# A change to a kernel

A Trainium2 kernel in raw Bass for eight cores. Each change is traced through the code before it is run; then its result is given, and at the end why.

## The inputs

From the reference program:

~~~python
D_MODEL = 2048
BATCH = 1
SEQ = 8192
DEPTH = 1
DEC_BATCH = 128
DEC_SEQ = 8
PAST_LEN = 8192
HEAD_DIM = 64
N_Q_HEADS = 16
N_KV_HEADS = 4
GROUP = N_Q_HEADS // N_KV_HEADS
ATTN_WIDTH = N_Q_HEADS * HEAD_DIM
KV_WIDTH = N_KV_HEADS * HEAD_DIM
WINDOW = 128
BLOCK = 128
CONV_CH = D_MODEL // 2
CONV_WIDTH = 31
D_FF = 256 * (-(-8 * D_MODEL // (3 * 256)))
ROPE_THETA = 10000.0
LN_EPS = 1e-5
ALPHA = (2 * DEPTH) ** 0.25
BETA = (8 * DEPTH) ** -0.25
ATTN_SCALE = HEAD_DIM ** -0.5
NEG = -1e30
N_IN = ATTN_WIDTH + 2 * KV_WIDTH + 2 * CONV_CH + 2 * D_MODEL
SPLITS = tuple(np.cumsum([ATTN_WIDTH, KV_WIDTH, KV_WIDTH, CONV_CH, CONV_CH, D_MODEL]).tolist())
def setup_inputs(seed: int = 0) -> dict:
    key = jax.random.key(seed)
    ks = jax.random.split(key, 26)
    nbuf = min(WINDOW, PAST_LEN)
    f32 = jnp.float32
    def nrm(k, shape, scale):
        return jax.random.normal(k, shape, f32) * scale
    return {
        "x_prompt": nrm(ks[0], (BATCH, SEQ, D_MODEL), 1.0),
        "x_sample": nrm(ks[1], (DEC_BATCH, DEC_SEQ, D_MODEL), 1.0),
        "c_prompt": nrm(ks[2], (BATCH, D_MODEL), 1.0),
        "c_sample": nrm(ks[3], (DEC_BATCH, D_MODEL), 1.0),
        "cache_k_win": nrm(ks[4], (DEPTH, DEC_BATCH, nbuf, N_KV_HEADS, HEAD_DIM), 1.0),
        "cache_v_win": nrm(ks[5], (DEPTH, DEC_BATCH, nbuf, N_KV_HEADS, HEAD_DIM), 1.0),
        "state_conv": nrm(ks[6], (DEPTH, DEC_BATCH, CONV_WIDTH - 1, CONV_CH), 0.5),
        "w_ada": nrm(ks[7], (DEPTH, D_MODEL, 6 * D_MODEL), 0.5 * D_MODEL ** -0.5),
        "b_ada": nrm(ks[8], (DEPTH, 6 * D_MODEL), 0.1),
        "w_in": nrm(ks[9], (DEPTH, D_MODEL, N_IN), D_MODEL ** -0.5),
        "attn_sinks": nrm(ks[10], (DEPTH, N_Q_HEADS), 0.5),
        "w_dw": nrm(ks[11], (DEPTH, CONV_WIDTH, CONV_CH), CONV_WIDTH ** -0.5),
        "b_dw": nrm(ks[12], (DEPTH, CONV_CH), 0.01),
        "cn_gain": 1.0 + nrm(ks[13], (DEPTH, CONV_CH), 0.01),
        "cn_bias": nrm(ks[14], (DEPTH, CONV_CH), 0.01),
        "w_br_attn": nrm(ks[15], (DEPTH, ATTN_WIDTH, D_MODEL), BETA * ATTN_WIDTH ** -0.5),
        "w_br_conv": nrm(ks[16], (DEPTH, CONV_CH, D_MODEL), BETA * CONV_CH ** -0.5),
        "w_out": nrm(ks[17], (DEPTH, D_MODEL, D_MODEL), BETA * D_MODEL ** -0.5),
        "ln1_gain": 1.0 + nrm(ks[18], (DEPTH, D_MODEL), 0.01),
        "ln1_bias": nrm(ks[19], (DEPTH, D_MODEL), 0.01),
        "w_ffn_gate": nrm(ks[20], (DEPTH, D_MODEL, D_FF), D_MODEL ** -0.5),
        "w_ffn_up": nrm(ks[21], (DEPTH, D_MODEL, D_FF), D_MODEL ** -0.5),
        "w_ffn_down": nrm(ks[22], (DEPTH, D_FF, D_MODEL), BETA * D_FF ** -0.5),
        "ln2_gain": 1.0 + nrm(ks[23], (DEPTH, D_MODEL), 0.01),
        "ln2_bias": nrm(ks[24], (DEPTH, D_MODEL), 0.01),
    }
~~~

## The kernel

This version passes the check below. Parts that the changes do not touch are left out, as marked.

~~~python
import numpy as np
from contextlib import ExitStack
import concourse.bass as bass
import concourse.mybir as mybir
from concourse.bass_utils import run_bass_kernel_spmd
F32 = mybir.dt.float32
BF16 = mybir.dt.bfloat16
AF = mybir.ActivationFunctionType
ALU = mybir.AluOpType
AX = mybir.AxisListType
D = 2048
NCORE = 8
ALPHA = 2.0 ** 0.25
EPS = 1e-5
# ... lines 15 to 21 stand in the diff
FT = [(0, 16), (16, 32), (32, 44)]
TILES = [8, 0, 1, 2, 3, 4, 5, 6, 7]
ALL = (0, 1, 2, 3, 4, 5, 6, 7)
ATT = [("s", n, 0) for n in range(4)] + [("p", b, i) for b in range(8) for i in range(4)]
NU = len(ATT)
def start_order():
    out, t = [], 0
    for k in range(16):
        out.append(("ada", k % 2, k // 2))
        while t < 10 and (t + 1) * 16 <= (k + 1) * 10:
# ... lines 32 to 49 stand in the diff
        out.append(("br", j))
        if j + 3 < 16:
            out.append(("gate", j + 3))
    return out
def ffn_units(th):
    lo, hi = FT[th]
    if th == 1:
        return [(j, c) for j in range(lo, hi) for c in range(3)]
    if th == 2:
        return [(j, c) for j in range(lo, hi - 2) for c in range(3)] + [(j, c) for c in range(3) for j in (hi - 2, hi - 1)]
    return [(0, 0), (0, 1), "T7", (1, 0), (1, 1), "T8", (0, 2), (1, 2)] + [(j, c) for j in range(2, hi) for c in range(3)]
# ... lines 61 to 67 stand in the diff
            out.append(("gate", j))
        elif j % 2 == 0:
# ... lines 70 to 78 left out
class Flag:
    def __init__(self, sem, at):
        self.sem, self.at, self.n = sem, at, 0
    def up(self, ins, key=None):
        ins.then_inc(self.sem, 1)
        self.n += 1
        if key is not None:
            self.at[key] = self.n
    def note(self, key):
        self.at[key] = self.n
class Landed:
    def __init__(self, sem, at):
        self.sem, self.at, self.n = sem, at, 0
    def up(self, ins, key=None):
        ins.then_inc(self.sem, 16)
        self.n += 16
        if key is not None:
            self.at[key] = self.n
    def note(self, key):
        self.at[key] = self.n
class Lane:
    def __init__(self, e, flag, final):
        self.e, self.flag, self.final, self.seen = e, flag, final, {}
    def wait_ge(self, flag, key):
        value = flag.at[key] if self.final else flag.at.get(key, 0)
        if value > self.seen.get(id(flag), 0):
            self.seen[id(flag)] = value
            self.e.wait_ge(flag.sem, value)
# ... lines 107 to 109 left out
    def go(self, ins, key=None):
        self.flag.up(ins, key)
    def step(self, ins, key=None):
        if self.flag.n > 0:
            ins._wait_ge(self.flag.sem, self.flag.n)
        self.flag.up(ins, key)
def emit(nc, at, bank, final):
    def din(name, shape):
        return nc.dram_tensor(name, list(shape), F32, kind="ExternalInput").ap()
    def dout(name, shape):
        return nc.dram_tensor(name, list(shape), F32, kind="ExternalOutput").ap()
    def dtmp(name, shape):
        return nc.dram_tensor(name, list(shape), F32, kind="Internal").ap()
# ... lines 123 to 129 stand in the diff
    stconv = din("stconv", [16, 30, 1024])
    w1 = din("w1", [14, 128, 4096])
    wgt = din("wgt", [16, 128, 4096])
    wbr = din("wbr", [8, 128, 4096])
    wo = din("wo", [8, 128, 4096])
# ... lines 135 to 142 stand in the diff
    lngb = din("lngb", [4, D])
    ropec = din("ropec", [128, 1280])
    ropes = din("ropes", [128, 1280])
    flagd = din("flagd", [128, 1])
    identd = din("identd", [128, 128])
# ... lines 148 to 157 left out
    modD = dtmp("modD", [2, 17, D])
    x1D = dtmp("x1D", [9, 128, D])
    with ExitStack() as st:
        def flag(name):
            return Flag(st.enter_context(nc.semaphore(name)), at.setdefault(name, {}))
        def landed(name):
            return Landed(st.enter_context(nc.semaphore(name)), at.setdefault(name, {}))
        def place(name, shape, dt, off):
            return nc.alloc_sbuf_tensor_at(name, list(shape), dt, offset=off)
        pe_done, act_done, dve_done = flag("pe_done"), flag("act_done"), flag("dve_done")
        ring_in = [landed(f"ring{i}_in") for i in range(NRING)]
        wo_in = {k: landed(f"wo{k}_in") for k in (0, 1, 2, 4, 5)}
        dx_in, du_in, dv_in = landed("dx_in"), landed("du_in"), landed("dv_in")
# ... lines 171 to 186 stand in the diff
        QO = UT + 40960
        GLU = QO + 18432
# ... lines 189 to 195 stand in the diff
        YO = UT + 126976
        RING = YO + 36864
        cur = [M0]
        def small(name, shape, dt=F32):
            size = int(np.prod(shape[1:])) * (4 if dt == F32 else 2)
            t = place(name, shape, dt, cur[0])
            cur[0] += -(-size // 32) * 32
            assert cur[0] <= TAB
            return t
        identb = small("identb", [128, 128], BF16)
        onesf = small("onesf", [128, 128])
        csT = small("csT", [128, 16, 17], BF16)
# ... lines 208 to 214 stand in the diff
        nsink = small("nsink", [128, 5, 4])
        flg = small("flg", [128, 1])
# ... lines 217 to 219 left out
        rstd0 = small("rstd0", [128, 2])
        nmr0 = small("nmr0", [128, 2])
# ... lines 222 to 229 stand in the diff
        uT = place("uT", [128, 16, 1280], BF16, UT)
        qT = place("qT", [128, 8, 1152], BF16, QO)
# ... lines 232 to 238 stand in the diff
        ysq = place("ysq", [128, 3, 384], F32, RO + 4608)
# ... lines 240 to 242 left out
        diag = place("diag", [128, 31, 128], BF16, DG)
# ... lines 244 to 246 left out
        P = [place(f"P{i}", [128, 4, 256], BF16, TM + 2048 * i) for i in range(2)]
        PT = place("PT", [128, 4, 2, 128], BF16, TM + 4096)
        Ob = place("Ob", [128, 256], BF16, TM + 6144)
# ... lines 250 to 252 left out
        xs = [place(f"xs{i}", [128, D], F32, YO + 8192 * i) for i in range(2)]
# ... lines 254 to 261 stand in the diff
        convT = place("convT", [128, 8, 1152], BF16, GLU)
# ... lines 263 to 286 left out
        def pool_program(e):
# ... lines 288 to 318 left out
            for key in ORDER:
# ... lines 320 to 331 left out
                if key == ("glu", 0):
                    mask_in.up(e.dma_start(out=mk[:], in_=maskd.rearrange("p (k c) -> p k c", c=256)))
# ... lines 334 to 342 stand in the diff
                    pool.wait_ge(act_done, ("convT", 2, 7))
                    for k in range(3):
                        wo_in[k].up(e.dma_start(out=woR[k][:], in_=wo[k]), "all")
                if key == ("gu", 36):
                    pool.wait_ge(pe_done, ("down", 1))
                    dx_in.up(e.dma_start(out=dxR[:], in_=w5[16]), "all")
# ... lines 349 to 355 stand in the diff
                    sp.wait_ge(xs_in[t % 2], t - 2)
                xs_in[t % 2].up(e.dma_start(out=xs[t % 2][:], in_=xin[t]), t)
                if t == 1:
                    const_in.up(e.dma_start(out=flg[:], in_=flagd))
# ... lines 360 to 372 stand in the diff
            sp.wait_ge(dve_done, "kf")
# ... lines 374 to 388 stand in the diff
            for t in range(8):
                gs_in.up(e.dma_start(out=g1s[t * 16:(t + 1) * 16, :], in_=modD[0, 1:17, :]), "all")
            sp.wait_ge(wo_in[5], "all")
            lng_in.up(e.dma_start(out=gain1[:], in_=lngb[0:1, :].broadcast_to([128, D])), "gain")
            sp.wait_ge(pe_done, ("br", 15))
            gp_in.up(e.dma_start(out=g1p[:], in_=modD[0, 0:1, :].broadcast_to([128, D])), "all")
            xres_in[1].up(e.dma_start(out=XS[1][:], in_=xin[TILES[1] + 1]), 1)
            sp.wait_ge(lng_in, "gain")
            lng_in.up(e.dma_start(out=bias1[:], in_=lngb[1:2, :].broadcast_to([128, D])), "all")
            xres_in[2].up(e.dma_start(out=XS[2][:], in_=xin[TILES[2] + 1]), 2)
            for p in range(9):
                sp.wait_ge(dve_done, ("x1", p))
                x1_out[p % 3].up(e.dma_start(out=x1D[TILES[p]], in_=XS[p % 3][:]), p)
                if p + 3 < 9:
                    sp.wait_ge(act_done, ("z1", p))
                    sp.wait_ge(x1_out[p % 3], p)
                    xres_in[p % 3].up(e.dma_start(out=XS[p % 3][:], in_=xin[TILES[p + 3] + 1]), p + 3)
            sp.wait_ge(act_done, ("z1", 8))
            sp.wait_ge(pe_done, ("T1", 8))
            for k in range(3):
                sp.wait_ge(x1_out[k], 6 + k)
            sp.wait_ge(pe_done, ("gu", 4))
# ... lines 411 to 413 left out
            for t in range(9):
                sp.wait_ge(pe_done, ("gu", 5 + t))
                xr_in[t].up(e.dma_start(out=XR[:, t, :], in_=x1D[t]), "all")
            sp.wait_ge(pe_done, ("gu", 20))
# ... lines 418 to 420 left out
            sp.wait_ge(pe_done, ("gu", 43))
            sp.wait_ge(ring_in[SLOT[("dl", 5)] % NRING], SLOT[("dl", 5)])
# ... lines 423 to 435 left out
        def pe_program(e):
            pe = Lane(e, pe_done, final)
            cursor, holder = {}, {}
            def take(u, among=ALL):
# ... lines 440 to 442 left out
                if b in holder:
                    for reader in (act_done, dve_done):
                        if ("free", holder[b]) in reader.at:
                            pe.wait_ge(reader, ("free", holder[b]))
# ... lines 447 to 455 left out
            def slot(*key):
                n = SLOT[key]
                pe.wait_ge(ring_in[n % NRING], n)
                return ring[n % NRING]
            def release(*key):
                pe_done.note(("ring", SLOT[key]))
            def group(out, pairs, u=None):
                for i, (lhsT, rhs) in enumerate(pairs):
                    ins = e.matmul(out, lhsT=lhsT, rhs=rhs, start=(i == 0), stop=(i == len(pairs) - 1))
                if u is not None:
                    pe_done.up(ins, u)
            def ada_cols(v, b, among):
                r = slot("ada", v, b)[:].rearrange("p (k c) -> p k c", c=256)
                u = ("ada", v, b)
                p = ps[take(u, among)]
                for jj in range(2):
                    for kc in range(16):
# ... lines 473 to 484 stand in the diff
                    pv = ps[b][:].bitcast(BF16).rearrange("p (k c) -> p k c", c=128)
                    for k8 in range(8):
                        kc = half * 8 + k8
                        ins = e.transpose(out=pv[:, k8, :], in_=ztile[:, kc * 128:(kc + 1) * 128], identity=identb[:])
                    pe_done.up(ins, (*u, half))
                pe_done.note(u)
            pe.wait_ge(ident_in, "ident")
            pe.wait_ge(act_done, "silu")
            for item in start_order():
                if item[0] == "ada":
                    ada_cols(item[1], item[2], ALL)
                else:
                    pe.wait_ge(act_done, ("z", item[1]))
                    turn(("T0", item[1]), zt0[item[1] % 2])
            def proj(name, i, chunks, ws):
                r = slot(name, i) if i is not None else slot(name)
                rv = r[:].rearrange("p (k c) -> p k c", c=256)
                for c, (lo, hi) in enumerate(chunks):
                    for w in ws:
                        u = (name, i, c, w)
                        p = ps[take(u)]
                        for kc in range(16):
                            pe.wait_ge(dve_done, ("u", kc))
# ... lines 508 to 548 left out
            def turn_p(n):
                u = ("PT", n)
                pv = ps[take(u, (4,))][:].bitcast(BF16).rearrange("p (h k q) -> p h k q", h=4, k=2)
                pe.wait_ge(act_done, ("exp", n))
                for h in range(4):
                    for kt in range(2):
                        ins = e.transpose(out=pv[:, h, kt, :], in_=P[n % 2][:, h, kt * 128:(kt + 1) * 128], identity=identb[:])
                pe_done.up(ins, u)
            def values(n):
                kind, b, i = ATT[n]
                u = ("O", n)
                p = ps[take(u, (5,))]
                pe.wait_ge(act_done, ("free", ("PT", n)))
# ... lines 562 to 575 stand in the diff
                u = ("OT", n)
                pv = ps[take(u, (5,))][:].bitcast(BF16)
                if kind == "p":
                    for gp in range(2):
                        ins = e.transpose(out=pv[:, gp * 128:(gp + 1) * 128], in_=Ob[:, gp * 128:(gp + 1) * 128], identity=identb[:])
# ... lines 581 to 585 left out
            def conv(i8, c, h):
                u = ("conv", i8, c)
                if h == 0:
                    p = ps[take(u, (6, 7))]
                else:
                    p = ps[bank[u]]
                pe.wait_ge(dve_done, ("diag", i8, h))
                npc = 384 if c < 2 else 256
                c0 = CH[c][0] - 126
                for w in range(16 * h, 31 if h else 16):
                    ins = e.matmul(p[:, 0:npc], lhsT=diag[:, w, :], rhs=gluT[:, i8, c0 + w:c0 + w + npc], start=(w == 0), stop=(w == 30),
                                   skip_group_check=True)
                    if c == 2:
# ... lines 599 to 624 stand in the diff
            for kind, j in gate_order():
# ... lines 626 to 640 left out
                else:
                    r = slot("brw", j // 2)[:].rearrange("p (j k c) -> p j k c", j=2, c=128)
                    pe.wait_ge(dve_done, ("free", ("OT", NU - 1)))
                    for c in range(3):
                        for w, src in ((0, qT), (1, convT)):
                            if w == 1:
                                pe.wait_ge(act_done, ("convT", c, 7))
# ... lines 648 to 651 left out
            def turn_x1(p):
                pe.wait_ge(act_done, ("z1", p))
# ... lines 654 to 732 left out
        def act_program(e):
            act = Lane(e, act_done, final)
            def psum(u):
                act.wait_ge(pe_done, u)
                return ps[bank.get(u, 0)]
            act.wait_ge(const_in, "all")
# ... lines 739 to 765 left out
            for t in range(10):
                u = ("v", t)
# ... lines 768 to 786 stand in the diff
                    act.wait_ge(gf_out[1], 7)
                p = ps[bank.get(("conv", i8, c), 0)]
                act.go(e.activation(out=Y[:, i8, c, :], in_=p[:, 0:384], func=AF.Identity, bias=cvT[:, i8, 0:1], scale=1.0), ("free", ("conv", i8, c)))
                if k >= 2:
# ... lines 791 to 806 stand in the diff
                for w in range(2):
# ... lines 808 to 877 left out
        def dve_program(e):
            dve = Lane(e, dve_done, final)
            def psum(u):
                dve.wait_ge(pe_done, u)
# ... lines 882 to 897 stand in the diff
                dve.go(e.tensor_copy(out=uT[:, 8:16, t * 128:(t + 1) * 128], in_=p[:].bitcast(BF16).rearrange("p (k c) -> p k c", c=128)), ("free", u))
            def stat(t):
# ... lines 900 to 904 left out
                dve.wait_ge(act_done, ("root", t))
# ... lines 906 to 917 left out
            dve.wait_ge(act_done, ("free", ("T0", 9, 0)))
# ... lines 919 to 924 left out
            for i8 in range(8):
                for c, (lo, hi) in enumerate(GCH):
# ... lines 927 to 929 left out
                    dve.wait_ge(act_done, ("sgt", k))
                    if c < 2:
                        dve.go(e.tensor_tensor(out=gluT[:, i8, lo - 96:hi - 96], in0=p[:, 0:hi - lo], in1=sgt[k % 2][:, 0:hi - lo], op=ALU.mult), ("free", u))
# ... lines 933 to 938 left out
                        dve.step(e.tensor_tensor(out=gf[i8 % 2][:], in0=p[:, 0:384], in1=sgt[k % 2][:, 0:384], op=ALU.mult), ("free", u))
# ... lines 940 to 942 left out
            dve.wait_ge(rope_in, "all")
            def rope(name, i, c, lo, hi, dst_a, dst_b, fp):
# ... lines 945 to 948 left out
                dve.go(e.tensor_tensor(out=rt[1][:, 0:n], in0=pa[:, 0:n], in1=rsin[:, lo:hi], op=ALU.mult), ("free", ua))
                pb = psum(ub)
                dve.go(e.tensor_tensor(out=rt[2][:, 0:n], in0=pb[:, 0:n], in1=rsin[:, lo:hi], op=ALU.mult))
                dve.go(e.tensor_tensor(out=rt[3][:, 0:n], in0=pb[:, 0:n], in1=rcos[:, lo:hi], op=ALU.mult), ("free", ub))
                dve.step(e.tensor_tensor(out=dst_a, in0=rt[0][:, 0:n], in1=rt[2][:, 0:n], op=ALU.subtract))
                dve.go(e.tensor_tensor(out=dst_b, in0=rt[3][:, 0:n], in1=rt[1][:, 0:n], op=ALU.add), ("rope", name, i, c))
                if fp:
                    dve.go(e.tensor_tensor(out=kf[:, 0, :], in0=rt[0][:, n - 256:n], in1=rt[2][:, n - 256:n], op=ALU.subtract))
# ... lines 957 to 965 stand in the diff
                                     in_=qT[:, :, 1024:1152].rearrange("p (i a) (t s) -> p a i t s", a=2, s=16)[:, ab, :, :, :]), "qs")
# ... lines 967 to 990 stand in the diff
                pv = psum(u)[:].bitcast(BF16)
                if kind == "p":
                    dve.go(e.tensor_copy(out=qT[:, 2 * i:2 * i + 2, b * 128:(b + 1) * 128], in_=pv[:, 0:256].rearrange("p (g q) -> p g q", g=2)), ("free", u))
# ... lines 994 to 1028 stand in the diff
                if n + 1 < NU:
                    biggest(n + 1)
                if n > 0:
                    turned_o(n - 1)
                for i8, c in older:
# ... lines 1034 to 1058 stand in the diff
            dve_done.note("sums")
            turned_o(NU - 1)
            for c in range(3):
                pm = psum(("stat", c, 0))
                dve.step(e.tensor_copy(out=cm[:, c, :], in_=pm[:, 0:384]), ("free", ("stat", c, 0)))
                dve.step(e.tensor_tensor(out=cr[:, c, :], in0=cm[:, c, :], in1=cm[:, c, :], op=ALU.mult))
                pq = psum(("stat", c, 1))
                dve.step(e.tensor_tensor(out=cr[:, c, :], in0=pq[:, 0:384], in1=cr[:, c, :], op=ALU.subtract), ("free", ("stat", c, 1)))
                dve_done.note(("cvar", c))
            for c in range(3):
                dve.wait_ge(act_done, ("croot", c))
                dve.go(e.reciprocal(out=cr[:, c, :], in_=cr[:, c, :]))
                for i8 in range(8):
# ... lines 1072 to 1077 stand in the diff
                    pa = psum(ua)
                    dve.wait_ge(act_done, ("free", ("gate", j, 1, c)))
                    dve.step(e.tensor_tensor(out=tA[:], in0=pa[:, 0:384], in1=sg[j % 3][:, 0, c * 384:(c + 1) * 384], op=ALU.mult), ("free", ua))
                    pc = psum(uc)
                    dve.go(e.tensor_tensor(out=tB[:], in0=pc[:, 0:384], in1=sg[j % 3][:, 1, c * 384:(c + 1) * 384], op=ALU.mult), ("free", uc))
# ... lines 1083 to 1088 left out
                dve.step(e.tensor_tensor(out=tw[:], in0=p[:], in1=G[:, cs], op=ALU.mult), ("free", u))
# ... lines 1090 to 1100 left out
            def before1(p):
                pp = p % 2
                dve.wait_ge(act_done, ("var1", p))
                dve.wait_ge(lng_in, "all")
# ... lines 1105 to 1156 left out
                dve.go(e.tensor_tensor(out=hT[:, jj, c * 384:(c + 1) * 384], in0=p[:, 0:384], in1=(tA if k % 2 == 0 else tB)[:], op=ALU.mult), ("free", u))
# ... lines 1158 to 1176 left out
                            dve.step(e.tensor_tensor(out=tW[:], in0=p[:], in1=(g2s if t == 8 else g2p)[:, cs], op=ALU.mult), ("free", u))
# ... lines 1178 to 1208 left out
    at, bank = {}, {}
# ... lines 1210 to 1221 left out
    return np.concatenate(parts, axis=1)
# ... lines 1223 to 1227 left out
def kernel(x_prompt, x_sample, c_prompt, c_sample, cache_k_win, cache_v_win, state_conv,
# ... lines 1229 to 1240 left out
    w1 = np.stack([_tile_w(w_in0[:, cols], 256)[0] for cols in glu + [ks, np.arange(1280, 1536)] + qs])
    wgt = np.stack([_tile_w(w_in0[:, np.concatenate([3584 + np.arange(j * 128, (j + 1) * 128), 5632 + np.arange(j * 128, (j + 1) * 128)])], 256)[0]
                    for j in range(16)])
    rows = np.concatenate([((2 * gp + x) * 4 + i) * 64 + head for i in range(4) for gp in range(2) for x in range(2)])
    wba, wbc = f(w_br_attn)[0][rows], f(w_br_conv)[0]
    wbr = np.stack([_tile_units([m[:, j * 128:(j + 1) * 128] for j in (2 * p, 2 * p + 1) for m in (wba, wbc)]) for p in range(8)])
    wo = f(w_out)[0].reshape(2, 8, 128, 4, 512).transpose(3, 0, 2, 1, 4).reshape(8, 128, 4096)
    wg, wu = f(w_ffn_gate)[0], f(w_ffn_up)[0]
    w4 = np.stack([_tile_units([wg[:, j * 128:(j + 1) * 128], wu[:, j * 128:(j + 1) * 128]]) for j in range(44)])
    wd = f(w_ffn_down)[0].reshape(44, 128, D)
    w5 = np.concatenate([wd[0:32].reshape(2, 2, 8, 128, 4, 512).transpose(0, 4, 1, 3, 2, 5).reshape(16, 128, 4096),
# ... lines 1252 to 1259 stand in the diff
    sinkd = np.concatenate([sinkp, sinks], axis=1).reshape(128, 20)
    wdwd = f(w_dw)[0].reshape(31, 8, 128).transpose(2, 1, 0).reshape(128, 248)
    cvd = np.stack([f(b_dw)[0], f(cn_gain)[0], f(cn_bias)[0]]).reshape(3, 8, 128).transpose(2, 1, 0).reshape(128, 24)
    lngb = np.stack([f(ln1_gain)[0], f(ln1_bias)[0], f(ln2_gain)[0], f(ln2_bias)[0]])
    identd = np.eye(128, dtype=np.float32)
# ... lines 1265 to 1276 left out
    for c in range(NCORE):
# ... lines 1278 to 1280 left out
        ck, cv, stc = cache_k_win[0, c * 16:(c + 1) * 16], cache_v_win[0, c * 16:(c + 1) * 16], state_conv[0, c * 16:(c + 1) * 16]
        pos = np.concatenate([c * 1024 - 128 + np.arange(1152), 8192 + np.arange(128) // 16])
# ... lines 1283 to 1292 stand in the diff
    if "nc" not in _CACHE:
# ... lines 1294 to 1310 left out
    return tuple(np.ascontiguousarray(a).astype(np.float32) for a in out)
~~~

## The check

Each version is built for the chip and then run in the instruction-level simulator with its race detector on. The run must end, and the outputs must be finite and agree with the reference within bounds. A version can fail by a data race, a semaphore race, a deadlock, NaN or inf, wrong values, a read of memory that it has not written, or a refusal by the build. The simulator fills memory that was never written with NaN and refuses most reads of bytes that still belong to an earlier tile.

## Change 1, to the kernel above

~~~diff
--- before.py
+++ after.py
@@ -15,7 +15,6 @@
 NEG = -1e30
 RT2048 = 2048.0 ** 0.5
 NRING = 4
-NBSL = 5
 CH = [(128, 512), (512, 896), (896, 1280)]
 GCH = [(96, 512), (512, 896), (896, 1280)]
 KCH = [(0, 512), (512, 896), (896, 1280)]
@@ -32,18 +31,27 @@
             out.append(("T", t))
             t += 1
     return out
+CORD = (1, 2, 0, 3, 4, 5, 6, 7)
 def pieces():
-    late = [("ada", 2, b) for b in range(8)] + [("ada", v, b) for b in range(8) for v in (3, 4)] + [("ada", 5, b) for b in range(8)]
-    conv = [("conv", i8, c, h) for i8 in range(8) for c in range(3) for h in range(2)]
-    steps = [late[2 * n:2 * n + 2] for n in range(4)]
-    late = late[8:]
-    mixed = []
-    for k in range(24):
-        mixed += [conv[2 * k], conv[2 * k + 1], late[k]]
+    def rows(v):
+        out = []
+        for b in range(8):
+            out.append(("ada", v, b))
+            if b > 1 and b % 2 == 0:
+                out.append(("row", v, b // 2 - 1))
+        return out + [("row", v, 3)]
+    late = rows(2) + [("ada", v, b) for b in range(8) for v in (3, 4)] + rows(5)
+    conv = [("conv", i8, c, h) for i8 in CORD for c in range(3) for h in range(2)]
+    steps = [late[0:2], conv[0:2]]
+    late, conv = late[2:], conv[2:]
+    for n in (3, 3, 2, 2):
+        steps.append(conv[:n] + late[:2])
+        late, conv = late[2:], conv[n:]
+    nl, nc = len(late), len(conv)
     for n in range(32):
-        steps.append(mixed[72 * n // 32:72 * (n + 1) // 32])
+        steps.append(conv[nc * n // 32:nc * (n + 1) // 32] + late[nl * n // 32:nl * (n + 1) // 32])
     return steps
-PIECES = pieces()
+PRE_A, PRE_B, *PIECES = pieces()
 def gate_order():
     out = [("gate", 0), ("gate", 1), ("gate", 2)]
     for j in range(16):
@@ -61,7 +69,7 @@
 def ring_order():
     out = [("ada", v, b) for kind, v, b in [x for x in start_order() if x[0] == "ada"]]
     out += [("glu", i) for i in range(8)] + [("k",), ("v",)] + [("q", i) for i in range(4)]
-    for step in PIECES:
+    for step in [PRE_A, PRE_B] + PIECES:
         out += [p for p in step if p[0] == "ada"]
     for kind, j in gate_order():
         if kind == "gate":
@@ -123,7 +131,7 @@
     xin = din("xin", [10, 128, D])
     cT = din("cT", [128, 16 * 17])
     kcTd = din("kcTd", [128, 2 * 16 * 128])
-    vcd = din("vcd", [128, 16 * 256])
+    vcd = din("vcd", [128, 16 * 260])
     stTd = din("stTd", [128, 8, 480])
     cachek = din("cachek", [16, 128, 256])
     cachev = din("cachev", [16, 128, 256])
@@ -135,8 +143,7 @@
     w4 = din("w4", [44, 128, 4096])
     w5 = din("w5", [22, 128, 4096])
     wa = din("wa", [48, 128, 4096])
-    badaT = din("badaT", [128, 64])
-    badar = din("badar", [2, D])
+    badaT = din("badaT", [128, 96])
     sinkd = din("sinkd", [128, 20])
     wdwd = din("wdwd", [128, 8 * 31])
     cvd = din("cvd", [128, 24])
@@ -171,16 +178,17 @@
         const_in, ident_in, mask_in, rope_in = landed("const_in"), landed("ident_in"), landed("mask_in"), landed("rope_in")
         state_in, cache_in = landed("state_in"), landed("cache_in")
         xs_in = [landed(f"xs{i}_in") for i in range(2)]
-        bsl_in = [landed(f"bsl{i}_in") for i in range(NBSL)]
-        row_out = [landed(f"row{i}_out") for i in range(2)]
+        row_out = landed("row_out")
         gf_out = [landed(f"gf{i}_out") for i in range(2)]
         kv_out, copy_out, y_out = landed("kv_out"), landed("copy_out"), landed("y_out")
         xres_in = [landed(f"xres{i}_in") for i in range(3)]
         x1_out = [landed(f"x1_{i}_out") for i in range(3)]
         gs_in, gp_in, lng_in, g2_in, lng2_in = landed("gs_in"), landed("gp_in"), landed("lng_in"), landed("g2_in"), landed("lng2_in")
         xr_in = [landed(f"xr{t}_in") for t in range(9)]
-        pair = [st.enter_context(nc.psum_tensor(f"pair{i}", [128, 1024], F32)) for i in range(4)]
-        ps = [pair[i // 2][:, (i % 2) * 512:(i % 2 + 1) * 512] for i in range(8)]
+        quad = [st.enter_context(nc.psum_tensor(f"quad{i}", [128, 2048], F32)) for i in range(2)]
+        pair = [quad[i // 2][:, (i % 2) * 1024:(i % 2 + 1) * 1024] for i in range(4)]
+        ps = [quad[i // 4][:, (i % 4) * 512:(i % 4 + 1) * 512] for i in range(8)]
+        ps += [ps[5][:, 384:448], ps[5][:, 448:512]]
         M0 = 16512
         TAB = M0 + 12800
         UT = TAB + 3072
@@ -189,7 +197,7 @@
         GS = GLU + 16896
         KO = GS + 9728
         VO = KO + 5120
-        RO = VO + 5120
+        RO = VO + 5248
         DG = RO + 10240
         MO = DG + 7936
         TM = MO + 1280
@@ -208,7 +216,9 @@
         tW2 = place("tW2", [128, 1024], F32, cur[0])
         mod1 = small("mod1", [128, 2, 16, 17])
         mod2 = small("mod2", [128, 2, 16, 17])
-        bT = small("bT", [128, 4, 16])
+        mod3 = small("mod3", [128, 2, 16, 17])
+        bT = small("bT", [128, 6, 16])
+        identf = small("identf", [128, 128])
         wdwT = small("wdwT", [128, 8, 31])
         cvT = small("cvT", [128, 8, 3])
         sink = small("sink", [128, 5, 4])
@@ -222,8 +232,7 @@
         sx = small("sx", [128, 2, 6, 4])
         rs = small("rs", [128, 2, 4])
         ln = small("ln", [128, 2, 12])
-        rowsb = [small(f"rowsb{i}", [17, 256]) for i in range(2)]
-        bsl = [small(f"bsl{i}", [17, 256]) for i in range(2)] + [place(f"bsl{i}", [17, 256], F32, TAB + 1024 * (i - 2)) for i in range(2, NBSL)]
+        rowq = place("rowq", [17, 512], F32, TAB)
         tA = place("tA", [128, 384], F32, TAB)
         tB = place("tB", [128, 384], F32, TAB + 1536)
         tW = place("tW", [128, 512], F32, TAB)
@@ -232,7 +241,7 @@
         gluT = place("gluT", [128, 8, 1056], BF16, GLU)
         gs = place("gs", [128, 8, 608], BF16, GS)
         kT = place("kT", [128, 2, 1280], BF16, KO)
-        vb = place("vb", [128, 10, 256], BF16, VO)
+        vb = place("vb", [128, 10, 4, 65], BF16, VO)
         rcos = place("rcos", [128, 1280], F32, RO)
         rsin = place("rsin", [128, 1280], F32, RO + 5120)
         ysum = place("ysum", [128, 3, 384], F32, RO)
@@ -254,8 +263,8 @@
         sgt = [place(f"sgt{i}", [128, 416], F32, YO + 1664 * i) for i in range(2)]
         gf = [place(f"gf{i}", [128, 384], F32, YO + 3328 + 1536 * i) for i in range(2)]
         rt = [place(f"rt{i}", [128, 512], F32, YO + 6400 + 2048 * i) for i in range(4)]
-        kcT = place("kcT", [128, 2, 16, 128], BF16, YO + 16384)
-        vcb = place("vcb", [128, 16, 256], BF16, YO + 24576)
+        kcT = place("kcT", [128, 2, 16, 128], BF16, YO + 16256)
+        vcb = place("vcb", [128, 16, 4, 65], BF16, YO + 24448)
         msn = place("msn", [128, 16, 128], BF16, YO + 32768)
         qs = place("qs", [128, 2, 16, 32], BF16, YO)
         Y = place("Y", [128, 8, 3, 384], F32, YO)
@@ -334,9 +343,10 @@
                     mask_in.up(e.dma_start(out=msc[:], in_=mscd))
                     mask_in.up(e.dma_start(out=msn[:], in_=msnd.rearrange("p (k c) -> p k c", c=128)), "all")
                 if key == ("glu", 2):
+                    pool.wait_ge(act_done, ("z", 9))
                     cache_in.up(e.dma_start(out=kcT[:], in_=kcTd.rearrange("p (a s c) -> p a s c", a=2, s=16)))
                 if key == ("glu", 4):
-                    cache_in.up(e.dma_start(out=vcb[:], in_=vcd.rearrange("p (s c) -> p s c", c=256)), "all")
+                    cache_in.up(e.dma_start(out=vcb[:], in_=vcd.rearrange("p (s g c) -> p s g c", g=4, c=65)), "all")
                 if key == ("glu", 6):
                     state_in.up(e.dma_start(out=gs[:, :, 0:480], in_=stTd), "all")
                 if key == ("gate", 9):
@@ -349,7 +359,7 @@
         def sp_program(e):
             sp = Lane(e, None, final)
             const_in.up(e.dma_start(out=craw[:], in_=cT))
-            const_in.up(e.dma_start(out=bT[:], in_=badaT.rearrange("p (v c) -> p v c", v=4)))
+            const_in.up(e.dma_start(out=bT[:], in_=badaT.rearrange("p (v c) -> p v c", v=6)))
             for t in range(10):
                 if t >= 2:
                     sp.wait_ge(act_done, ("z", t - 2))
@@ -360,13 +370,9 @@
                     const_in.up(e.dma_start(out=wdwT[:], in_=wdwd.rearrange("p (i w) -> p i w", w=31)))
                     const_in.up(e.dma_start(out=cvT[:], in_=cvd.rearrange("p (i w) -> p i w", w=3)))
                     const_in.up(e.dma_start(out=sink[:], in_=sinkd.rearrange("p (i w) -> p i w", w=4)), "all")
+            rope_in.up(e.dma_start(out=identf[:], in_=identd))
             rope_in.up(e.dma_start(out=rcos[:], in_=ropec))
             rope_in.up(e.dma_start(out=rsin[:], in_=ropes), "all")
-            def bias_slice(k):
-                c0 = (k % 8) * 256
-                bsl_in[k % NBSL].up(e.dma_start(out=bsl[k % NBSL][:], in_=badar[k // 8:k // 8 + 1, c0:c0 + 256].broadcast_to([17, 256])), k)
-            for k in range(NBSL):
-                bias_slice(k)
             for i8 in range(8):
                 sp.wait_ge(dve_done, ("gf", i8))
                 gf_out[i8 % 2].up(e.dma_start(out=cnew[i8], in_=gf[i8 % 2][:, 226:384]), i8)
@@ -374,15 +380,11 @@
             kv_out.up(e.dma_start(out=knew, in_=kf[:]))
             sp.wait_ge(act_done, "vf")
             kv_out.up(e.dma_start(out=vnew, in_=vf[:]), "all")
-            for k in range(NBSL, 16 + NBSL):
-                sp.wait_ge(dve_done, ("row", k - NBSL))
-                c0 = ((k - NBSL) % 8) * 256
-                row_out[(k - NBSL) % 2].up(e.dma_start(out=modD[(k - NBSL) // 8, :, c0:c0 + 256], in_=rowsb[(k - NBSL) % 2][:]), k - NBSL)
-                if k < 16:
-                    sp.wait_ge(bsl_in[k % NBSL], k - NBSL)
-                    bias_slice(k)
-            for k in range(2):
-                sp.wait_ge(row_out[k], 14 + k)
+            for g in range(2):
+                for q in range(4):
+                    sp.wait_ge(dve_done, ("row", g, q))
+                    row_out.up(e.dma_start(out=modD[g, :, q * 512:(q + 1) * 512], in_=rowq[:]), (g, q))
+            sp.wait_ge(row_out, (1, 3))
             sp.wait_ge(act_done, ("convT", 2, 7))
             xres_in[0].up(e.dma_start(out=XS[0][:], in_=xin[9]), 0)
             sp.wait_ge(pe_done, ("gate", 15))
@@ -473,12 +475,14 @@
                         ins = e.matmul(p[:, jj * 32:jj * 32 + 17], lhsT=r[:, kc, jj * 128:(jj + 1) * 128], rhs=csT[:, kc, :], start=(kc == 0), stop=(kc == 15))
                 pe_done.up(ins, u)
                 release("ada", v, b)
-            def ada_rows(v, b, among):
-                r = slot("ada", v, b)[:].rearrange("p (k c) -> p k c", c=256)
-                u = ("ada", v, b)
+            def gate_row(v, q, among):
+                u = ("row", v, q)
                 p = ps[take(u, among)]
-                group(p[0:17, 0:256], [(csT[:, kc, :], r[:, kc, :]) for kc in range(16)], u)
-                release("ada", v, b)
+                for b in (2 * q, 2 * q + 1):
+                    pe.wait_ge(dve_done, ("free", ("ada", v, b)))
+                for k in range(4):
+                    ins = e.matmul(p[0:17, k * 128:(k + 1) * 128], lhsT=mod3[:, v // 4, 4 * q + k, :], rhs=identf[:], start=True, stop=True)
+                pe_done.up(ins, u)
             def turn(u, ztile):
                 for half in range(2):
                     b = take((*u, half))
@@ -562,14 +566,14 @@
                 for h in range(4):
                     if kind == "p":
                         for kt in range(2):
-                            ins = e.matmul(p[:, h * 64:(h + 1) * 64], lhsT=PT[:, h, kt, :], rhs=vb[:, b + kt, h * 64:(h + 1) * 64],
+                            ins = e.matmul(p[:, h * 65:(h + 1) * 65], lhsT=PT[:, h, kt, :], rhs=vb[:, b + kt, h, :],
                                            start=(kt == 0), stop=(kt == 1))
                     else:
                         s = 4 * b + h
                         for g in range(4):
                             row = slice(32 * g, 32 * g + 32)
-                            e.matmul(p[row, h * 64:(h + 1) * 64], lhsT=PT[:, h, 0, row], rhs=vcb[:, s, g * 64:(g + 1) * 64], start=True, stop=False)
-                            ins = e.matmul(p[row, h * 64:(h + 1) * 64], lhsT=PT[:, h, 1, row], rhs=vb[:, 9, g * 64:(g + 1) * 64], start=False, stop=True)
+                            e.matmul(p[row, h * 65:(h + 1) * 65], lhsT=PT[:, h, 0, row], rhs=vcb[:, s, g, :], start=True, stop=False)
+                            ins = e.matmul(p[row, h * 65:(h + 1) * 65], lhsT=PT[:, h, 1, row], rhs=vb[:, 9, g, :], start=False, stop=True)
                 pe_done.up(ins, u)
             def turn_o(n):
                 kind, b, i = ATT[n]
@@ -599,26 +603,31 @@
                         ins = e.matmul(p[:, 256:384], lhsT=diag[:, w, :], rhs=gs[:, i8, w * 16:w * 16 + 128], start=False, stop=(w == 30),
                                        skip_group_check=True)
                 pe_done.up(ins, (*u, h))
+            for v, b in [a[1:] for a in PRE_A]:
+                ada_cols(v, b, (4,))
+            pe.wait_ge(rope_in, "all")
             pe.wait_ge(mask_in, "all")
             pe.wait_ge(cache_in, "all")
             pe.wait_ge(state_in, "all")
             pe.wait_ge(act_done, ("v", 9))
             pe.wait_ge(dve_done, "qs")
             scores(0)
+            for i8, c, h in [a[1:] for a in PRE_B]:
+                conv(i8, c, h)
             for n in range(NU):
-                turn_p(n)
                 if n + 1 < NU:
                     scores(n + 1)
+                turn_p(n)
                 if n > 0:
                     pe.wait_ge(dve_done, ("free", ("O", n - 1)))
                     turn_o(n - 1)
                 for kind, *a in PIECES[n]:
                     if kind == "conv":
                         conv(*a)
-                    elif a[0] in (2, 5):
-                        ada_rows(*a, (4,))
+                    elif kind == "row":
+                        gate_row(*a, (4,))
                     else:
-                        ada_cols(*a, (4,))
+                        ada_cols(*a, (8, 9))
                 values(n)
             pe.wait_ge(dve_done, ("free", ("O", NU - 1)))
             turn_o(NU - 1)
@@ -768,19 +777,18 @@
                 p = psum(u)
                 if t >= 8:
                     act.go(e.activation(out=vf[:, t - 8, :], in_=p[:, 0:256], func=AF.Copy), "vf")
-                act.go(e.activation(out=vb[:, t, :], in_=p[:, 0:256], func=AF.Copy), ("free", u))
+                act.go(e.activation(out=vb[:, t, :, 0:64], in_=p[:, 0:256].rearrange("p (h d) -> p h d", h=4), func=AF.Copy), ("free", u))
                 act_done.note(("v", t))
             def exps(n):
                 m = n % 2
                 act.wait_ge(dve_done, ("negm", n))
                 for h in range(4):
                     p = ps[bank.get(("S", n, h), 0)]
-                    act.go(e.activation(out=P[m][:, h, :], in_=p[:, 0:256], func=AF.Exp, bias=sx[:, m, 1, h:h + 1], scale=0.125,
-                                        accum_out=sx[:, m, 3, h:h + 1]), ("free", ("S", n, h)))
+                    act.go(e.activation(out=P[m][:, h, :], in_=p[:, 0:256], func=AF.Exp, bias=sx[:, m, 1, h:h + 1], scale=0.125), ("free", ("S", n, h)))
                 act_done.note(("exp", n))
                 act.go(e.activation(out=sx[:, m, 4, :], in_=sx[:, m, 2, :], func=AF.Exp), ("esk", n))
             def conv(i8, c):
-                k = 3 * i8 + c
+                k = 3 * CORD.index(i8) + c
                 act.wait_ge(pe_done, ("conv", i8, c, 1))
                 if k == 0:
                     act.wait_ge(gf_out[0], 6)
@@ -791,16 +799,16 @@
                     act.wait_ge(dve_done, ("sum", k - 2))
                 act.step(e.activation(out=sq[k % 2][:], in_=Y[:, i8, c, :], func=AF.Square), ("sq", k))
             exps(0)
-            later = []
+            later = [(a[0], a[1]) for kind, *a in PRE_B if a[2] == 1]
             for n in range(NU):
                 u = ("PT", n)
                 p = psum(u)
                 act.go(e.activation(out=PT[:].rearrange("p h k q -> p (h k q)"), in_=p[:].bitcast(BF16), func=AF.Copy), ("free", u))
+                if n + 1 < NU:
+                    exps(n + 1)
                 for i8, c in later:
                     conv(i8, c)
                 later = [(a[0], a[1]) for kind, *a in PIECES[n] if kind == "conv" and a[2] == 1]
-                if n + 1 < NU:
-                    exps(n + 1)
             for i8, c in later:
                 conv(i8, c)
             def gate(j):
@@ -882,16 +890,17 @@
                 return ps[bank.get(u, 0)]
             dve.go(e.memset(onesf[:], 1.0 / 1024))
             dve.go(e.memset(eps_t[:], EPS))
+            dve.go(e.memset(vb[:, :, :, 64:65], 1.0))
             dve.wait_ge(const_in, "all")
             dve.go(e.tensor_scalar(out=bT[:, 1, :], in0=bT[:, 1, :], scalar1=1.0, scalar2=None, op0=ALU.add))
             dve.go(e.tensor_scalar(out=bT[:, 3, :], in0=bT[:, 3, :], scalar1=1.0, scalar2=None, op0=ALU.add), "bT")
             dve.go(e.tensor_scalar(out=nsink[:], in0=sink[:], scalar1=-1.0, scalar2=None, op0=ALU.mult))
             def ada_cols(v, b):
                 u = ("ada", v, b)
-                dst, src = (mod1, v) if v < 2 else (mod2, v - 3)
+                dst, src, row = {0: (mod1, 0, 0), 1: (mod1, 1, 1), 2: (mod3, 0, 4), 3: (mod2, 0, 2), 4: (mod2, 1, 3), 5: (mod3, 1, 5)}[v]
                 p = psum(u)
                 dve.go(e.tensor_tensor(out=dst[:, src, 2 * b:2 * b + 2, :], in0=p[:, 0:64].rearrange("p (j c) -> p j c", j=2)[:, :, 0:17],
-                                       in1=bT[:, 2 * (v > 1) + src, 2 * b:2 * b + 2].unsqueeze(2).to_broadcast([128, 2, 17]), op=ALU.add), ("free", u))
+                                       in1=bT[:, row, 2 * b:2 * b + 2].unsqueeze(2).to_broadcast([128, 2, 17]), op=ALU.add), ("free", u))
             def turned0(t):
                 u = ("T0", t, 1)
                 p = psum(u)
@@ -957,9 +966,21 @@
                     dve.go(e.tensor_tensor(out=kf[:, 1, :], in0=rt[3][:, n - 256:n], in1=rt[1][:, n - 256:n], op=ALU.add), "kf")
             for c, (lo, hi) in enumerate(KCH):
                 rope("k", None, c, lo, hi, kT[:, 0, lo:hi], kT[:, 1, lo:hi], c == 2)
+            def diagonal(i8, h):
+                lo, hi = (0, 16) if h == 0 else (16, 31)
+                at = CORD.index(i8)
+                if at > 0:
+                    dve.wait_ge(pe_done, ("conv", CORD[at - 1], 2, h))
+                dve.go(e.tensor_tensor(out=diag[:, lo:hi, :], in0=identb[:].unsqueeze(1).to_broadcast([128, hi - lo, 128]),
+                                       in1=wdwT[:, i8, lo:hi].unsqueeze(2).to_broadcast([128, hi - lo, 128]), op=ALU.mult), ("diag", i8, h))
             for i in range(4):
                 for c, (lo, hi) in enumerate(CH):
                     rope("q", i, c, lo, hi, qT[:, 2 * i, lo - 128:hi - 128], qT[:, 2 * i + 1, lo - 128:hi - 128], False)
+                if i == 1:
+                    dve.wait_ge(ident_in, "ident")
+                    dve.wait_ge(kv_out, "all")
+                if 1 <= i < 3:
+                    diagonal(CORD[0], i - 1)
             dve.fence()
             for ab in range(2):
                 dve.go(e.tensor_copy(out=qs[:, ab, :, :].rearrange("p s (i t) -> p i t s", i=4),
@@ -967,24 +988,21 @@
             def biggest(n):
                 m = n % 2
                 dve.wait_ge(pe_done, ("S", n))
-                for h in range(4):
-                    p = ps[bank.get(("S", n, h), 0)]
-                    dve.go(e.tensor_reduce(out=sx[:, m, 0, h:h + 1], in_=p[:, 0:256], axis=AX.X, op=ALU.max))
+                dve.go(e.tensor_reduce(out=sx[:, m, 0, :], in_=quad[0][:].rearrange("p (h c) -> p h c", h=4)[:, :, 0:256], axis=AX.X, op=ALU.max))
                 i = 4 if ATT[n][0] == "s" else ATT[n][2]
                 if n >= 2:
                     dve.wait_ge(act_done, ("esk", n - 2))
                 dve.step(e.scalar_tensor_tensor(out=sx[:, m, 1, :], in0=sx[:, m, 0, :], scalar=-0.125, in1=nsink[:, i, :], op0=ALU.mult, op1=ALU.min))
                 dve.step(e.tensor_tensor(out=sx[:, m, 2, :], in0=sx[:, m, 1, :], in1=sink[:, i, :], op=ALU.add), ("negm", n))
-            def recip(n):
+            def norm(n):
                 m = n % 2
+                u = ("O", n)
+                p = psum(u)[:, 0:260].rearrange("p (h d) -> p h d", h=4)
                 dve.wait_ge(act_done, ("esk", n))
-                dve.step(e.tensor_tensor(out=sx[:, m, 3, :], in0=sx[:, m, 3, :], in1=sx[:, m, 4, :], op=ALU.add))
+                dve.step(e.tensor_tensor(out=sx[:, m, 3, :], in0=p[:, :, 64], in1=sx[:, m, 4, :], op=ALU.add))
                 dve.step(e.reciprocal(out=sx[:, m, 5, :], in_=sx[:, m, 3, :]))
-            def norm(n):
-                u = ("O", n)
-                p = psum(u)
-                dve.step(e.tensor_tensor(out=Ob[:].rearrange("p (h d) -> p h d", h=4), in0=p[:, 0:256].rearrange("p (h d) -> p h d", h=4),
-                                         in1=sx[:, n % 2, 5, :].unsqueeze(2).to_broadcast([128, 4, 64]), op=ALU.mult), ("free", u))
+                dve.step(e.tensor_tensor(out=Ob[:].rearrange("p (h d) -> p h d", h=4), in0=p[:, :, 0:64],
+                                         in1=sx[:, m, 5, :].unsqueeze(2).to_broadcast([128, 4, 64]), op=ALU.mult), ("free", u))
             def turned_o(n):
                 kind, b, i = ATT[n]
                 u = ("OT", n)
@@ -994,35 +1012,24 @@
                 else:
                     dst = qT[:, :, 1024:1152].rearrange("p (i g) (t s) -> p g i t s", g=2, s=16)
                     src = pv[:, 0:512].rearrange("p (h g x i t) -> p h g x i t", h=4, g=2, x=2, i=4)
-                    for h in range(4):
-                        for x in range(2):
-                            half = slice(64 * x, 64 * x + 64)
-                            for g in range(2):
-                                dve.go(e.tensor_copy(out=dst[half, g, :, :, 4 * b + h], in_=src[half, h, g, x, :, :]), ("free", u))
+                    for x in range(2):
+                        half = slice(64 * x, 64 * x + 64)
+                        for g in range(2):
+                            dve.go(e.tensor_copy(out=dst[half, g, :, :, 4 * b:4 * b + 4].rearrange("p i t h -> p h i t"), in_=src[half, :, g, x, :, :]), ("free", u))
             def sums(i8, c):
-                k = 3 * i8 + c
+                k = 3 * CORD.index(i8) + c
                 dve.wait_ge(act_done, ("sq", k))
-                if i8 == 0:
+                if k < 3:
                     dve.step(e.tensor_copy(out=ysum[:, c, :], in_=Y[:, i8, c, :]))
                     dve.go(e.tensor_copy(out=ysq[:, c, :], in_=sq[k % 2][:]), ("sum", k))
                 else:
                     dve.step(e.tensor_tensor(out=ysum[:, c, :], in0=ysum[:, c, :], in1=Y[:, i8, c, :], op=ALU.add))
                     dve.go(e.tensor_tensor(out=ysq[:, c, :], in0=ysq[:, c, :], in1=sq[k % 2][:], op=ALU.add), ("sum", k))
-            def diagonal(i8, h):
-                lo, hi = (0, 16) if h == 0 else (16, 31)
-                if i8 > 0:
-                    dve.wait_ge(pe_done, ("conv", i8 - 1, 2, h))
-                dve.go(e.tensor_tensor(out=diag[:, lo:hi, :], in0=identb[:].unsqueeze(1).to_broadcast([128, hi - lo, 128]),
-                                       in1=wdwT[:, i8, lo:hi].unsqueeze(2).to_broadcast([128, hi - lo, 128]), op=ALU.mult), ("diag", i8, h))
             dve.wait_ge(mask_in, "all")
-            dve.wait_ge(ident_in, "ident")
+            for v, b in [a[1:] for a in PRE_A]:
+                ada_cols(v, b)
             biggest(0)
-            recip(0)
-            dve.wait_ge(kv_out, "all")
-            diagonal(0, 0)
-            diagonal(0, 1)
-            older, later = [], []
-            rows = 0
+            older, later = [], [(a[0], a[1]) for kind, *a in PRE_B if a[2] == 1]
             for n in range(NU):
                 if n > 0:
                     norm(n - 1)
@@ -1034,25 +1041,22 @@
                     sums(i8, c)
                 older, later = later, []
                 for kind, *a in PIECES[n]:
-                    if kind == "ada" and a[0] in (2, 5):
-                        u = ("ada", *a)
-                        dve.wait_ge(bsl_in[rows % NBSL], rows)
-                        if rows >= 2:
-                            dve.wait_ge(row_out[rows % 2], rows - 2)
+                    if kind == "row":
+                        u = ("row", *a)
+                        g, q = a[0] // 4, a[1]
+                        if g + q > 0:
+                            dve.wait_ge(row_out, (g, q - 1) if q > 0 else (0, 3))
                         p = psum(u)
-                        dve.go(e.tensor_tensor(out=rowsb[rows % 2][:], in0=p[0:17, 0:256], in1=bsl[rows % NBSL][:], op=ALU.add), ("free", u))
-                        dve_done.note(("row", rows))
-                        rows += 1
+                        dve.go(e.tensor_copy(out=rowq[:], in_=p[0:17, :]), ("free", u))
+                        dve_done.note(("row", g, q))
                     elif kind == "ada":
                         ada_cols(*a)
                     elif kind == "conv":
                         i8, c, h = a
-                        if c == 2 and i8 < 7:
-                            diagonal(i8 + 1, h)
+                        if c == 2 and i8 != CORD[-1]:
+                            diagonal(CORD[CORD.index(i8) + 1], h)
                         if h == 1:
                             later.append((i8, c))
-                if n + 1 < NU:
-                    recip(n + 1)
             norm(NU - 1)
             for i8, c in older + later:
                 sums(i8, c)
@@ -1072,6 +1076,7 @@
                     dve.step(e.tensor_tensor(out=Y[:, i8, c, :], in0=Y[:, i8, c, :], in1=cm[:, c, :], op=ALU.subtract))
                     dve.step(e.tensor_tensor(out=Y[:, i8, c, :], in0=Y[:, i8, c, :], in1=cr[:, c, :], op=ALU.mult), ("cnorm", c, i8))
             dve.wait_ge(act_done, ("convT", 2, 7))
+            dve.wait_ge(row_out, (1, 3))
             for j in range(16):
                 for c in range(3):
                     ua, uc = ("br", j, c, 0), ("br", j, c, 1)
@@ -1252,8 +1257,7 @@
                          wd[32:44].reshape(6, 2, 128, D).transpose(0, 2, 1, 3).reshape(6, 128, 4096)])
     wa = _tile_w(f(w_ada)[0], 256)
     ba = f(b_ada)[0].reshape(6, D)
-    badaT = ba[[0, 1, 3, 4]].reshape(4, 16, 128).transpose(2, 0, 1).reshape(128, 64)
-    badar = ba[[2, 5]]
+    badaT = ba[[0, 1, 3, 4, 2, 5]].reshape(6, 16, 128).transpose(2, 0, 1).reshape(128, 96)
     sk = f(attn_sinks)[0].reshape(4, 4)
     sinkp = np.broadcast_to(sk.T[None], (128, 4, 4))
     sinks = np.broadcast_to(np.repeat(sk.reshape(16), 8)[:, None, None], (128, 1, 4))
@@ -1283,10 +1287,10 @@
         ang = pos.astype(np.float32)[None, :] * inv[np.arange(128) % 32][:, None]
         maskd = np.concatenate([m_prev, m_own, m_none if c == 0 else m_prev, m_own], axis=1)
         m = dict(xin=xin, cT=cvec.reshape(17, 16, 128).transpose(2, 1, 0).reshape(128, 272), kcTd=halves(ck),
-                 vcd=cv.reshape(16, 128, 256).transpose(1, 0, 2).reshape(128, -1),
+                 vcd=np.concatenate([cv.reshape(16, 128, 4, 64), np.ones((16, 128, 4, 1), np.float32)], axis=3).transpose(1, 0, 2, 3).reshape(128, -1),
                  stTd=stc.reshape(16, 30, 8, 128).transpose(3, 2, 1, 0).reshape(128, 8, 480),
                  cachek=ck.reshape(16, 128, 256), cachev=cv.reshape(16, 128, 256), stconv=stc,
-                 w1=w1, wgt=wgt, wbr=wbr, wo=wo, w4=w4, w5=w5, wa=wa, badaT=badaT, badar=badar, sinkd=sinkd, wdwd=wdwd, cvd=cvd, lngb=lngb,
+                 w1=w1, wgt=wgt, wbr=wbr, wo=wo, w4=w4, w5=w5, wa=wa, badaT=badaT, sinkd=sinkd, wdwd=wdwd, cvd=cvd, lngb=lngb,
                  ropec=np.cos(ang), ropes=np.sin(ang), flagd=np.full((128, 1), 0.0 if c == 0 else 1.0), identd=identd,
                  maskd=maskd, mscd=mscd, msnd=msnd)
         in_maps.append({k: np.ascontiguousarray(v, dtype=np.float32) for k, v in m.items()})
~~~

### Trace

1. The diff in order.
- Drops `NBSL`; adds `CORD`; new `pieces()` with "row" items and `PRE_A, PRE_B, *PIECES`; the ring order takes PRE_A and PRE_B first.
- `vcd` grows to 260 columns per slot, `badaT` to 96, and `badar` goes.
- Semaphores: `bsl_in` goes, `row_out` becomes one.
- PSUM: two `quad` tensors. `ps` gets entries 8 and 9, which are columns 384:448 and 448:512 of `ps[5]`.
- SBUF: `RO` moves by 128; `mod3`, `identf`, `rowq` are new; `vb` and `vcb` get a 65th column; `kcT` and `vcb` move down 128 bytes.
- Pool waits `("z", 9)`; SP loads `identf` and stores rows.
- PE: `gate_row`, values with 65 columns, `scores(n + 1)` before `turn_p(n)`, `ada_cols(*a, (8, 9))`.
- ACT: no `accum_out`, `exps(n + 1)` earlier, conv numbering by `CORD`.
- DVE: ones memset, `mod3` target, early `diagonal`, one `biggest` reduce, `norm` takes the sum from PSUM, fewer `turned_o` copies, row copies, a wait on `row_out`.

2. Are the steps counted rightly? `rows(2)` is 12 items, the v=3,4 list is 16, `rows(5)` is 12, so late is 40 and conv is 48. PRE_A takes ada (2,0) and (2,1). PRE_B takes conv (1,0,0) and (1,0,1). Steps 0 to 3 take 3, 3, 2, 2 convs and 2 late items each. That leaves 36 convs and 30 late items for 32 steps, which makes the 36 units of NU. PIECES[0] carries late items ada (2,2) and row (2,0). The ring sees ada in the same order PE issues it.

3. Do convs overwrite inputs still needed in the Y area? `Y[:, i8]` occupies 4608 bytes from YO + 4608·i8. Chunk 1 and chunk 2 cover 4608 to 13824. `qs` ends at 4096 and `kcT` begins at 16256. Cumulative convs after units 0 to 3 are 5, 8, 10, 12, so channel 0 starts in unit 4, after `scores(3)` in unit 2 read `qs`. Channel 3 starts later still. The early writes overlap `rt`, whose last use precedes "qs", which PE waits on. `gf[1]` is covered by the wait on `gf_out[1]`. The order `CORD` closes this.

4. Do the moved buffers fit? `kcT` runs 16256 to 24448; `vcb` is 16·260·2 = 8320, so it ends at 32768, where `msn` starts. `xs[1]` ends at 16384, so `kcT` overlaps its last 128 bytes; `pool.wait_ge(act_done, ("z", 9))` orders that. `vb` needs 5200 of 5248 bytes. The small area loses four [17,256] tiles (4096 bytes) and gains 2176 + 128 + 512. It shrinks.

5. Who writes the 65th columns? `e.memset(vb[:, :, :, 64:65], 1.0)` on DVE for `vb`, and the host's `np.ones` for `vcb`. PE waits on the much later "qs" on the same counter before values. Whether an earlier buffer aliases `vb` lies in left-out lines.

6. `mod3` and rows. DVE writes slot 0 for v=2 and slot 1 for v=5, with bias rows 4 and 5, matching host order `[0, 1, 3, 4, 2, 5]`. Rows 1 and 3 still get the added one. `gate_row` waits on `("free", ("ada", v, b))` for b = 2q and 2q+1, then uses `identf`, for which PE waits `rope_in`. All four 128-column groups finish one after another in bank 4. Each `start=True` clears bits only, so earlier data survives.

7. Could the row chain hang? DVE waits `row_out` (g, q-1), SP stores after DVE's `("row", g, q)`, and SP reaches that loop after `kv_out`. DVE's wait on `kv_out` inside the q ropes needs `kf` (already issued) and "vf", which ACT makes from v groups that PE issues before q. No cycle appears.

8. Softmax pipeline. `scores(n + 1)` reuses banks 0 to 3 after `("free", ("S", n, h))` from ACT, and those exps follow `negm` n, so `biggest(n)` has read. `exps(n+2)` overwrites `sx[:, m, 4]` only after `negm` n+2, which DVE issues after `norm(n)`. `P` and `PT` reuse goes through ACT's wait on PT n, which PE issues after its earlier reads. This order holds, with the denominators coming from the 65th product column.

9. Entries 8 and 9 deserve a bank check: both are in bank 5, next to O and OT. Does anything order DVE's reads of one against PE's writes of the other? `take` waits on `holder[b]`, and the printed part indexes by b, so entries 5, 8 and 9 have separate holders. Lines 440 to 442 and 447 to 455 are left out; the printed lookup is per entry.

10. First trip, n=0. PE issues `scores(1)`, `turn_p(0)`, three convs, then `ada_cols(2, 2, (8, 9))` into bank 5, columns 384 up. Next is `gate_row(2, 0, (4,))`, which waits for ada (2,0) and (2,1), not (2,2). Then `values(0)` takes entry 5 and waits `("free", ("PT", 0))` from ACT. None of these waits is on DVE's `("free", ("ada", 2, 2))`. DVE's `ada_cols(2, 2)` reads `p[:, 0:64]` of that entry after PE's count for it, all 128 partitions. PE's `values(0)` writes columns 0:260 of the same bank on the same quadrants. Nothing orders that read and that write.

11. A middle trip, n=10. PE waits `("free", ("O", 9))`, issues `turn_o(9)` into bank 5, then convs in 6 and 7, then perhaps an `ada_cols` into entry 8 or 9. DVE's `turned_o(9)` reads bank 5 once `turn_o(9)` is done. PE's ada matmuls wait only for the previous holder of their own entry. Again a PE write and a DVE read in one bank × quadrant are unordered. The Trainium skill's PSUM page says TensorE writing while VectorE reads the same bank × 32-partition quadrant collides even at disjoint columns, and that the hardware does not stall but raises an error. It says to guard by bank, not by address.

12. Does sharing also break accumulation? TensorE matmuls complete in program order, and each ada group runs to its end before `values` opens a group, so no partial sum is cut by a bit clear. The fault is only the collision. Before the change, attention-phase ada groups used bank 4, whose holder chain covered the whole bank.

13. Remaining places. `turned_o` merges four heads with matching four-dimensional shapes. The reduce over `quad[0]` gives [128, 4]. `rowq` shares TAB with `tA`, and `dve.wait_ge(row_out, (1, 3))` protects its last store. `diagonal` for `CORD[0]` waits for the identity and `kv_out`.

14. Weighing: waits, values and space hold in the printed lines. The unordered PE write and DVE read in bank 5 are met from unit 0 and recur in nearly every unit that carries an ada piece. The forecast is a data race of the PSUM bank kind. The doubt is whether the detector works by bank, since the bytes are disjoint.

Verdict before the run: it fails with a data race (chance of passing: 30 in 100).

### Result

The version failed with a data race.

~~~text
PsumBankConflict: PSUM bank conflict (core 0): DVE READ(quad1) and the earlier PE WRITE(quad1) both use PSUM bank 5, partitions 0-31, and nothing orders them: the earlier instruction is PE instruction #2452 and engine DVE is only synchronized with PE instructions through #2422.
Prior Instruction I-3427 :  PE Matmult out=[dt.float32@quad1_set+707:[[2048, 32], [1, 65]]] in=[dt.bfloat16@vb_74_set+2340:[[2600, 128], [1, 65]], dt.bfloat16@PT_89_set+896:[[1024, 128], [1, 32]]] start_tensor_calc=False stop_tensor_calc=True tile_size=(128, 32) tile_position=(0, 0) 
Current Instruction I-18165 : DVE TensorTensor out=[dt.float32@mod3_49_set+68:[[544, 128], [1, 34]]] in=[dt.float32@quad1_set+896:[[2048, 128], [32, 2], [1, 17]], dt.float32@bT_50_set+68:[[96, 128], [1, 2], [0, 17]]] op=AluOpType.add  update:S[dve_done]++1
~~~

## Trying a fix

Step 10 found this. The read at `quad1` offset 896 is entry 8, writing `mod3` from offset 68: ada (2, 2). PE offset 707 is bank 5, column 195, head 3 of `values(0)`. PE #2422 to #2452 spans four `gate_row` matmuls and 26 in `values`.

~~~diff
--- before.py
+++ after.py
@@ -189,5 +189,4 @@
         pair = [quad[i // 2][:, (i % 2) * 1024:(i % 2 + 1) * 1024] for i in range(4)]
         ps = [quad[i // 4][:, (i % 4) * 512:(i % 4 + 1) * 512] for i in range(8)]
-        ps += [ps[5][:, 384:448], ps[5][:, 448:512]]
         M0 = 16512
         TAB = M0 + 12800
@@ -628,5 +627,5 @@
                         gate_row(*a, (4,))
                     else:
-                        ada_cols(*a, (8, 9))
+                        ada_cols(*a, (4,))
                 values(n)
             pe.wait_ge(dve_done, ("free", ("O", NU - 1)))
~~~

The ada groups return to bank 4, whose one holder chain also covers PT and the gate rows, so each PE write waits for the previous reader. The new waits are on DVE's ada reads before `turn_p(n + 1)` or the next piece; DVE needs no later PE group to reach them, so no cycle is seen. Bank 5 keeps O and OT alone. The remaining doubt is a second fault that the first hid, such as an alias in left-out lines. Chance of passing: 82 in 100.

The patched version passed the check.

The run confirms that with ada in bank 4 the check passes; the patched version was not run on a chip. The patch cures the fault and gives up ada's place outside PT's bank. No run tested the hunk that drops entries 8 and 9 alone. The forecast's "The new waits are on DVE's ada reads" is too narrow: ada groups can now also wait for ACT's PT copy or DVE's row copy. No other printed place needs mending.

## Why change 1 failed

Before the change one entry of `ps` was one bank, so `holder[b]` guarded the whole bank. Entries 8 and 9 broke that by sharing entry 5's bank.

The PSUM page says a TensorE write and a VectorE read at once in one bank × quadrant raise `PSUM_COLLISION` and that colliding readers mostly get wrong data. On a chip the harm comes when the two overlap in time; no chip run is shown here.

The trace in hindsight. Step 10 decided it, and it named the very pair. Its "reads `p[:, 0:64]`" is too wide: the line goes on to `[:, :, 0:17]`, so 34 columns are read. Step 11's "wait only for the previous holder" is false: `slot("ada", v, b)` also waits on `ring_in`; that wait is on a load's count, not on DVE's. Its "perhaps" can be settled: unit 10 carries ada (4,1), after a single conv piece and not convs in both 6 and 7. Step 3's "`qs` ends at 4096" is false: 2·16·32 BF16 elements are 2048 bytes, so it ends at 2048. The bytes 4608 to 13824 that it gives to "Chunk 1 and chunk 2" belong to channels 1 and 2, since `Y[:, i8]` goes by channel. The conclusion there stands. Step 9 rested partly on left-out lines of `take`, and step 7's v-before-q order on left-out PE lines. The failing run settles that `take` did not order the two entries, and step 14's doubt whether the detector works by bank. The patched version's pass agrees with step 12 on bank 4.

To carry over. When a change carves a new PSUM entry out of columns of an existing bank, check that every two accesses by different engines to that bank on a shared quadrant are ordered, whichever entries they use, since the PSUM page's rule goes by bank × quadrant and not by column.
